# A change to a kernel

A Trainium2 kernel in raw Bass. Each change is traced through the code before it is run; then its result is given, and at the end why.

## The inputs

From the reference program:

~~~python
D_MODEL = 1024
BATCH = 1
SEQ = 256
DEPTH = 1
D_MIX = D_MODEL
N_GROUPS = 4
GROUP_W = D_MIX // N_GROUPS
A_HEADS = 4
A_QK_DIM = GROUP_W // A_HEADS // 2
A_V_DIM = 2 * A_QK_DIM
B_HEADS = 4
B_HEAD_DIM = GROUP_W // B_HEADS
MOBA_BLOCK = 256
MOBA_TOPK = 3
C_HEADS = 4
C_V_DIM = GROUP_W // C_HEADS
C_K_DIM = C_V_DIM // 2
GLA_RANK = 16
GLA_TAU = 16.0
GLA_CHUNK = 64
D_WIDTH = GROUP_W
D_BLOCKS = 4
D_BLOCK_DIM = D_WIDTH // D_BLOCKS
CONV_W = 4
LRU_C = 8.0
N_EXPERTS = 32
TOP_K = 4
D_FF = D_MODEL
SWIGLU_ALPHA = 1.702
SWIGLU_LIMIT = 7.0
MOE_BLOCK = 128
Q_BLOCK = 128
EPS = 1e-6
A_Q = A_HEADS * 2 * A_QK_DIM
A_K = A_HEADS * 2 * A_QK_DIM
A_V = A_HEADS * A_V_DIM
B_Q = GROUP_W
B_K = GROUP_W
B_V = GROUP_W
C_Q = C_HEADS * C_K_DIM
C_K = C_HEADS * C_K_DIM
C_V = C_HEADS * C_V_DIM
C_G = GLA_RANK
C_R = C_HEADS * C_V_DIM
D_X = D_WIDTH
D_G = D_WIDTH
D_IN = A_Q + A_K + A_V + B_Q + B_K + B_V + C_Q + C_K + C_V + C_G + C_R + D_X + D_G
DEPTH_2 = 2
SSD_EXPAND = 2
def setup_inputs(seed=0):
    out = dict(first_inputs(seed))
    for name, value in second_inputs(seed + 1).items():
        if name != "x":
            out[name + "_2"] = value
    return out
def setup_inputs(seed=0):
    import zlib
    import numpy as np
    out = dict(_drawn_inputs(seed))
    spreads = {}
    factors = {'a_q_gain': 4.051,
     'a_k_gain': 4.673,
     'a_lam_k1': 3.68,
     'a_lam_q2': 200.0,
     'a_out_gain': 3.04,
     'b_q_gain': 8.0,
     'b_k_gain': 8.0,
     'c_b_g': 3.78,
     'c_out_gain': 4.027,
     'd_conv_b': 2.675,
     'd_b_a': 30.257,
     'd_b_x': 8.0,
     'router_b': 2.974,
     'exp_b_up': 8.0,
     'exp_b_down': 8.0,
     'ffn1_post_g_2': 3.593,
     'mix_post_g_2': 2.726,
     'ssd_d_2': 4.616,
     'ssd_norm_g_2': 3.051,
     's5_lambda_re_2': 64.0,
     's5_lambda_im_2': 24.496,
     's5_b_re_2': 34.368,
     's5_b_im_2': 35.064,
     's5_c_re_2': 34.488,
     's5_c_im_2': 34.488,
     's5_log_step_2': 25.68,
     'ffn2_pre_g_2': 4.119,
     'ffn2_post_g_2': 16.505}
    for name, (base, spread) in spreads.items():
        noise = np.random.default_rng([zlib.crc32(name.encode()), seed]).standard_normal(out[name].shape)
        drawn = base * np.exp(spread * noise) if base else spread * noise
        out[name] = __import__('jax').numpy.asarray(drawn.astype(out[name].dtype))
    for name, factor in factors.items():
        out[name] = (out[name] * factor).astype(out[name].dtype)
    return out
~~~

## The kernel

This version passes the check below. Parts that the changes do not touch are left out, as marked.

~~~python
from contextlib import ExitStack
import concourse.bass as bass
from concourse import mybir
P = 128
D = 1024
TOK = 256
TT = TOK // P
KT = D // P
W = 256
SLOTS = 6
TILES12 = 12 // SLOTS
NE = 32
TOPK = 4
BT = 64
OVER = 16
NB = NE + OVER
ESLOTS = 6
# ... lines 18 to 43 left out
NV1 = _n
# ... lines 45 to 50 left out
NV2 = _n
NV2A = V2["conv_w"]
def build(nc, a, out, upto=99):
    ctx = ExitStack()
    with ctx:
        def sb(name, shape, dt=F32):
            return ctx.enter_context(nc.sbuf_tensor(name, shape, dt))
        sems = {}
        def sem(name):
            if name not in sems:
                sems[name] = ctx.enter_context(nc.semaphore(name))
            return sems[name]
# ... lines 63 to 65 left out
        ffn_buf = sb("ffn_buf", [P, 2048])
        hidden = ffn_buf[:, 0:1024].rearrange("p (a b c) -> p a b c", b=2, c=W)
        gated = ffn_buf[:, 1024:2048].rearrange("p (a b c) -> p a b c", b=2, c=W)
        post_gain = sb("post_gain", [P, D])
        ident = sb("ident", [P, P])
# ... lines 71 to 78 left out
        itmp = sb("itmp", [P, P + 4 + NB], I32)
        vec1 = sb("vec1", [P, NV1])
        vec2 = sb("vec2", [P, NV2])
        small = sb("small", [P, 256])
        AW = 21568 + 12288
        with nc.sbuf_tensor("arena", [P, AW], F32) as arena:
            pass
        with ExitStack() as second:
            def alias(name, n, dt=F32):
                return second.enter_context(nc.sbuf_tensor(name, [P, n], dt))
# ... lines 89 to 103 left out
        def view(at, *shape, of=arena):
            n = 1
            for s in shape:
                n *= s
            assert at + n <= of.shape[1], (at, shape)
            v = of[:, at:at + n]
            if len(shape) == 2:
                v = v.rearrange("p (a b) -> p a b", b=shape[1])
            elif len(shape) == 3:
                v = v.rearrange("p (a b c) -> p a b c", b=shape[1], c=shape[2])
            return v
        def col(t, c):
            return t[:, c:c + 1]
        def bank(b, *shape):
            v = ps[:, b, :]
            n = 1
            for s in shape:
                n *= s
            v = v[:, 0:n]
            if len(shape) == 2:
                v = v.rearrange("p (a b) -> p a b", b=shape[1])
            elif len(shape) == 3:
                v = v.rearrange("p (a b c) -> p a b c", b=shape[1], c=shape[2])
            return v
        uT = view(0, KT, TOK)
        mean32 = view(33728, P)
        w_ready = [sem(f"w_ready{s}") for s in range(SLOTS)]
        w_used = sem("w_used")
        def load_tile(sp, T, rnd, src, by_rows=False):
# ... lines 133 to 135 left out
            sp.wait_ge(w_used, number + 1)
            sp.sem_inc(sem("slots_taken"), 1)
            if by_rows:
                dst = ring[:, s, :].rearrange("p (j n) -> p j n", n=D)
                src = src.rearrange("(j p) n -> p j n", p=P)
            else:
                dst = ring[:, s, :].rearrange("p (k n) -> p k n", n=W)
                src = src.rearrange("(k p) n -> p k n", p=P)
            sp.dma_start(dst, src).then_inc(w_ready[s], 16)
        def load_slot(sp, T, rnd, src, width=None):
            s = T % SLOTS
            rounds = rnd + T // SLOTS
            sp.wait_ge(w_used, rounds * SLOTS + s + 1)
            sp.sem_inc(sem("slots_taken"), 1)
            dst = ring[:, s, :] if width is None else ring[:, s, :].rearrange("p (j n) -> p j n", n=width)
            sp.dma_start(dst, src).then_inc(w_ready[s], 16)
# ... lines 152 to 160 stand in the diff
            sp.sem_inc(w_ready[s], 16)
        def landed(pe, T, rnd):
            pe.wait_ge(w_ready[T % SLOTS], (rnd + T // SLOTS + 1) * 16)
        def multiplied(eng, T, rnd):
            eng.wait_ge(w_used, (rnd + T // SLOTS + 1) * SLOTS + T % SLOTS + 1)
# ... lines 166 to 172 left out
        T_WOUT1 = T_ADA2 + 16
        T_MOE = T_WOUT1 + 4
# ... lines 175 to 203 left out
        def sp_program(sp):
            sp.sem_inc(w_used, SLOTS)
# ... lines 206 to 220 left out
                T += 1
            if upto < 2:
# ... lines 223 to 247 stand in the diff
            with sp.Fori(0, nl) as li:
                r = li * ROUNDS + (blocks - NE)
# ... lines 250 to 282 left out
        def pre_norm_act(act):
# ... lines 284 to 287 left out
            nc.scalar.activation(ss[:, 2:4], ss[:, 0:2], ACT.Sqrt, bias=eps, scale=1.0 / D).then_inc(
# ... lines 289 to 302 left out
        def post_norm_act(act, half, p, done):
            bias, scale = (eps_half, 4.0 / D) if half else (eps, 1.0 / D)
            for t in range(TT):
# ... lines 306 to 311 left out
                nc.scalar.activation(ss[:, 2 + t:3 + t], ss[:, t:t + 1], ACT.Sqrt, bias=bias, scale=scale).then_inc(
# ... lines 313 to 323 left out
        def rms_act(act, n):
            for t in range(TT):
# ... lines 326 to 331 left out
                nc.scalar.activation(ss[:, 2 + t:3 + t], ss[:, t:t + 1], ACT.Sqrt, bias=eps, scale=1.0 / D).then_inc(
# ... lines 333 to 351 left out
        def mix_u_act(act, n, gain, shift=None):
            for k in (2, 3, 6, 7):
                src = turned(act, n, k)
                nc.scalar.activation(uT[:, k, :], src, ACT.Identity, bias=shift(k) if shift else zero,
                                     scale=gain(k)).then_inc(sem("u_bank57"), 1)
# ... lines 357 to 366 left out
        def feature_tile(pe, T, rnd, b, rhs, part=None, strip=None):
# ... lines 368 to 377 left out
            return ins.then_inc(w_used, 1)
# ... lines 379 to 383 left out
        def split_upper(act, li, s, T, rnd):
# ... lines 385 to 387 left out
            nc.scalar.activation(MWH[s % 2], ring[:, T % SLOTS, :], ACT.Copy).then_inc(sem("split_upper"), 1)
        def split_lower(dve, li, s, T):
            dve.wait_ge(sem("split_upper"), li * NSPLIT + s + 1)
            nc.vector.tensor_tensor(MWL[s % 2], ring[:, T % SLOTS, :], MWH[s % 2].bitcast(F32),
                                    ALU.subtract).then_inc(w_used, 1)
        def split_feature_tile(pe, s, T, rnd, b, uh, ul, part=None):
# ... lines 394 to 418 left out
        def token_tile(pe, T, rnd, outs, lhs):
# ... lines 420 to 425 left out
            return ins.then_inc(w_used, 1)
        def constants(pool):
# ... lines 428 to 437 left out
            g.affine_select(out=ident[:], in_=ident[:], compare_op=ALU.not_equal, fill=1.0, base=0,
                            pattern=[[-1, P]], channel_multiplier=1)
            g.affine_select(out=mask_qk[:], in_=mask_qk[:], compare_op=ALU.is_ge, fill=NEG, base=0,
                            pattern=[[-1, P]], channel_multiplier=1)
            g.affine_select(out=tri[:, 0:P], in_=tri[:, 0:P], compare_op=ALU.is_ge, fill=0.0, base=0,
                            pattern=[[1, P]], channel_multiplier=-1)
# ... lines 444 to 452 left out
                pool.drain()
# ... lines 454 to 459 stand in the diff
            nc.vector.tensor_scalar(itmp[:, P + 1:P + 2], itmp[:, P:P + 1], 4, None, ALU.arith_shift_right)
            dve.drain()
            nc.vector.tensor_scalar(itmp[:, P + 1:P + 2], itmp[:, P + 1:P + 2], 1, None, ALU.bitwise_and)
# ... lines 463 to 466 left out
        stage = view(20480, P)
# ... lines 468 to 476 left out
        WT = view(11776, 8, 384)
# ... lines 478 to 490 stand in the diff
            cnt = 0
            def rows(name, src, n):
                nonlocal cnt
                dma(stage[V1[name]:V1[name] + n, :], src).then_inc(s, 16)
# ... lines 495 to 505 left out
            for name, n in (("a_q_gain", 32), ("a_k_gain", 32), ("b_q_gain", 64), ("b_k_gain", 64),
                            ("a_out_gain", 64), ("c_out_gain", 64)):
                for j in range(P // n):
                    r = V1[name]
                    dma(stage[r:r + 1, j * n:(j + 1) * n], a[name]).then_inc(s, 16)
# ... lines 511 to 523 left out
            dma(router, a["router_w"][0].rearrange("(k p) n -> p k n", p=P)).then_inc(s, 16)
            dma(routb, bcast(a["router_b"])).then_inc(s, 16)
# ... lines 526 to 537 left out
            nc.vector.memset(small[:, 254:255], 0.0).then_inc(sem("stage_used"), 1)
            nc.vector.memset(one, 1.0).then_inc(sem("zeroed"), 1)
# ... lines 540 to 547 stand in the diff
            nc.vector.tensor_tensor(mod_cols(0, 0, 16).rearrange("p (q c) -> p q c", c=4), ps[:, 0:4, 0:4],
                                    vec1[:, b:b + 16].rearrange("p (q c) -> p q c", c=4), ALU.add)
            mod_gain(dve, 0)
        def mod_gain(dve, half):
            dve.drain()
            g = V1[("norm1_g", "norm2_g")[half]]
            nc.vector.scalar_tensor_tensor(out=mod_cols(half, 8), in0=mod_cols(half, 8), scalar=1.0,
                                           in1=vec1[:, g:g + 8], op0=ALU.add, op1=ALU.mult).then_inc(
# ... lines 556 to 572 left out
        def mod_slice(pe, T, b, k):
# ... lines 574 to 578 left out
            ins.then_inc(w_used, 1)
# ... lines 580 to 598 left out
        def mod_pe(pe):
            pe.sem_inc(sem("tile_mm"), 1)
            pe.wait_ge(sem("cond_ready"), 1)
            for k in range(KT):
                mod_slice(pe, T_ADA + k, 0, k)
                if k == 5:
# ... lines 605 to 613 stand in the diff
        NF = len(WIN1_FEATURE)
        NCK = TOK // 64
# ... lines 616 to 687 left out
        def gla_out_pe(pe):
# ... lines 689 to 704 left out
            pe.sem_inc(e_used, ESLOTS - FREE_SLOTS)
# ... lines 706 to 761 left out
            ins.then_inc(sem("heads_out_raw"), 1)
        def v_token(dve, n, b, j):
# ... lines 764 to 770 stand in the diff
            act.drain()
            nc.scalar.activation(clam[:, 2:4], clam[:, 2:4], ACT.Ln, bias=one).then_inc(sem("lru_outputs"), 1)
# ... lines 773 to 791 left out
            nc.scalar.activation(E, E, ACT.Exp).then_inc(sem("decay_exps"), 1)
            act.wait_ge(sem("lam_sums"), 1)
            nc.scalar.activation(lam[:, 0:2], lam[:, 0:2], ACT.Exp).then_inc(sem("qk_rms"), 1)
            act.wait_ge(sem("lru_inputs"), 1)
            nc.scalar.activation(OC2, RG[:, 0, :, :], ACT.Tanh, scale=-1.0)
            nc.scalar.activation(OC, RG[:, 0, :, :], ACT.Exp).then_inc(sem("lru_outputs"), 1)
# ... lines 798 to 899 left out
        def attention_dve(dve):
            def read(r):
# ... lines 902 to 914 left out
                scale = (32 if r < 2 else 64) ** -0.5
# ... lines 916 to 959 left out
        def attention_act(act):
            for r in range(3):
                S, nmx, sums = S_of[r % 2], nmx_of[r % 2], sums_of[r % 2]
                act.wait_ge(sem("row_max"), r + 1)
                scale = (32 if r < 2 else 64) ** -0.5
                for q, c in ((0, slice(0, P)), (1, slice(P, 384))):
                    for i in range(4):
                        j = 4 * q + i
                        ins = nc.scalar.activation(S[:, i, c], S[:, i, c], ACT.Exp, bias=nmx[:, j:j + 1],
                                                   scale=scale, accum_out=sums[:, j:j + 1])
# ... lines 970 to 1055 left out
        def wout1_pe(pe):
# ... lines 1057 to 1069 left out
            ins.then_inc(w_used, 1)
            for n in range(1, 4):
# ... lines 1072 to 1079 left out
                ins.then_inc(w_used, 1)
# ... lines 1081 to 1087 left out
        def wout1_dve(dve):
            for t in range(TT):
                if t:
                    multiplied(dve, T_WOUT1 + 3, 0)
                else:
                    dve.wait_ge(sem("y_half"), 1)
                nc.vector.tensor_tensor(xn[:, t, :], y_ps[:, t, :], gmod[:, 0, :], ALU.mult)
# ... lines 1095 to 1108 stand in the diff
            pool.wait_ge(sem("x_new"), 2)
            by_half = a["exp_b_up"][0].rearrange("e (g h n) -> h e g n", g=2, h=2)
            for q in range(4):
                pool.dma_start(b_rows[32 * q:32 * q + 32], by_half[q // 2]).then_inc(sem("moe_small_in"), 16)
            pool.dma_start(b_down[0:NE, :], a["exp_b_down"][0]).then_inc(sem("moe_small_in"), 16)
        MOE_SMALL_IN = 16 * 5
        def blocks_of(eng):
            eng.wait_ge(sem("blocks"), 1)
            return eng.value_load(itmp[0:1, P + 3:P + 4], min_val=NE, max_val=NB)
        def router_pe(pe):
            for t in range(TT):
                for k in range(KT):
                    if t == 0:
                        u_strip(pe, 1, k)
                    ins = nc.tensor.matmul(bank(1, TT, NE)[:, t, :], uT[:, k, t * P:(t + 1) * P], router[:, k, :],
                                           start=(k == 0), stop=(k == KT - 1))
            ins.then_inc(sem("router_mm"), 1)
            for t in range(TT):
# ... lines 1127 to 1133 stand in the diff
            nc.tensor.matmul(o[:, 0, :], tri[:, 0:P], m[:, 0, :], start=True, stop=True)
            nc.tensor.matmul(o[:, 1, :], tri[:, P:2 * P], m[:, 0, :], start=True, stop=False)
            nc.tensor.matmul(o[:, 1, :], tri[:, 0:P], m[:, 1, :], start=False, stop=True)
            nc.tensor.matmul(o[:, 2, :], tri[:, P:2 * P], m[:, 0, :], start=True, stop=False)
            nc.tensor.matmul(o[:, 2, :], tri[:, P:2 * P], m[:, 1, :], start=False, stop=True).then_inc(
                sem("router_mm"), 1)
# ... lines 1140 to 1142 left out
            ins.then_inc(sem("router_mm"), 1)
            pe.wait_ge(sem("router_step"), 4)
            pe.wait_ge(sem("moe_small_in"), MOE_SMALL_IN)
            for t in range(TT):
                for h in range(2):
                    nc.tensor.matmul(ps[:, 2 * t + h, :], gT[0:NE, t * P:(t + 1) * P],
                                     b_down[0:NE, 512 * h:512 * h + 512], start=True, stop=False,
                                     skip_group_check=True)
# ... lines 1151 to 1157 stand in the diff
            nc.vector.memset(halves, 0.0)
            nc.vector.memset(rank[:, :, NE:], -1.0)
# ... lines 1160 to 1166 stand in the diff
            for h in range(2):
                nc.vector.memset(halves[64 * h:64 * h + 64, 64 * h:64 * h + 64], 1.0)
            nc.vector.tensor_copy(lane, itmp[:, P + 2:P + 3])
            dve.drain()
            nc.vector.tensor_scalar(owner[:, 0:NE], iota_t[:, 0:NE], lane, None, ALU.is_equal)
            dve.wait_ge(sem("moe_small_in"), MOE_SMALL_IN)
            nc.vector.tensor_copy(b_parts, b_rows)
            dve.drain()
            for h in range(2):
                lo = slice(64 * h + 32, 64 * h + 64)
                nc.vector.tensor_tensor(b_parts[lo], b_rows[lo], b_parts[lo].bitcast(F32), ALU.subtract)
            dve.wait_ge(sem("router_mm"), 1)
            nc.vector.tensor_tensor(L, bank(1, TT, NE), routb.unsqueeze(1).to_broadcast([P, TT, NE]), ALU.add)
            dve.drain()
            for t in range(TT):
                nc.vector.max(m8[:, t, :], L[:, t, :])
# ... lines 1183 to 1200 left out
            nc.vector.tensor_tensor(R[:, 1, :, :], R[:, 1, :, :], R[:, 2, :, :], ALU.add).then_inc(
# ... lines 1202 to 1206 left out
            nc.vector.tensor_reduce(rs[:, :, 1:2], gates, AX, ALU.add)
            dve.drain()
            nc.vector.reciprocal(rs[:, :, 2:3], rs[:, :, 1:2])
            dve.drain()
# ... lines 1211 to 1217 stand in the diff
            nc.vector.tensor_scalar(more[:, 0, :], o[:, TT, :], float(BT), None, ALU.is_gt)
            for k in (1, 2):
                nc.vector.tensor_scalar(more[:, k, :], o[:, TT, :], float((k + 1) * BT), None, ALU.is_gt)
# ... lines 1221 to 1224 left out
            nc.vector.tensor_tensor(more[:, 0, :], more[:, 0, :], more[:, 2, :], ALU.add)
            dve.drain()
            nc.vector.tensor_tensor_scan(more[:, 1, :], R[:, 4, 0, :], more[:, 0, :], 0.0, ALU.mult, ALU.add)
            dve.drain()
# ... lines 1229 to 1235 stand in the diff
            each = iota_t[:, 0:OVER].unsqueeze(2).to_broadcast([P, OVER, NE])
            nc.vector.tensor_tensor(past, until, each, ALU.is_le)
# ... lines 1238 to 1250 left out
            nc.vector.tensor_scalar(of[:, 2, :], of[:, 2, :], float(BT), None, ALU.mult).then_inc(sem("blocks"), 1)
# ... lines 1252 to 1262 left out
        def passes_mm(out_, wh, wl, xh, xl, w_is_lhs, start, stop, skip):
            for n, (w_, x_) in enumerate(((wh, xh), (wh, xl), (wl, xh))):
                ins = nc.tensor.matmul(out_, w_ if w_is_lhs else x_, x_ if w_is_lhs else w_,
# ... lines 1266 to 1286 stand in the diff
            def pick():
                for k in range(KT):
# ... lines 1289 to 1292 left out
            def up_slice(w, k):
                for g, b in ((0, B_GATE), (1, B_LIN)):
                    for h in range(2):
                        cs = slice(D * g + HALF * h, D * g + HALF * h + HALF)
                        ins = nc.tensor.matmul(ps[BT * h:BT * h + BT, b, :], xe[:, k, :], w[:, cs], start=False,
                                               stop=(k == KT - 1), skip_group_check=True)
                    if k == KT - 1 and g == 0:
                        ins.then_inc(sem("expert_up"), 1)
                return ins
# ... lines 1302 to 1314 left out
                return ins
            blocks = blocks_of(pe)
# ... lines 1317 to 1323 stand in the diff
                    nc.tensor.matmul(bank((B_GATE, B_LIN)[g], HALF), pick_bias, b_parts[:, g, :], start=True, stop=False,
# ... lines 1325 to 1332 stand in the diff
                        up_slice(ring[:, T % SLOTS, :], k).then_inc(w_used, 1)
                pe.wait_ge(sem("sel_g_ready"), b + 1)
# ... lines 1335 to 1340 left out
                pe.wait_ge(sem("y_copied"), b + 1)
# ... lines 1342 to 1348 stand in the diff
                pe.wait_ge(sem("picked_read"), b + 2)
                for c in range(4):
# ... lines 1351 to 1356 stand in the diff
            return blocks - NE
        def experts_act(act):
            def copy_picked(count):
                act.wait_ge(sem("picked"), count)
                nc.scalar.activation(xe, bank(B_PICK, KT, BT), ACT.Copy).then_inc(sem("picked_read"), 1)
            blocks = blocks_of(act)
            copy_picked(1)
            with act.Fori(0, blocks) as b:
                act.wait_ge(sem("expert_gate"), b + 1)
                nc.scalar.activation(X_sig, X_gate, ACT.Sigmoid, scale=1.702).then_inc(sem("expert_sigmoid"), 1)
                copy_picked(b + 2)
                act.wait_ge(sem("hidden_turned"), b + 1)
                nc.scalar.activation(hidden_t.rearrange("p c h n -> p (c h n)"), bank(B_GATE, HALF), ACT.Copy).then_inc(
                    sem("hidden_t"), 1)
                act.wait_ge(sem("put_mm"), b + 1)
                nc.scalar.activation(scat, bank(B_TURN, TOK), ACT.Copy).then_inc(sem("scat_ready"), 1)
                multiplied(act, T_MOE + SLOTS - 1, b)
                nc.scalar.activation(y_sb, bank(B_PICK, HALF), ACT.Copy).then_inc(sem("y_copied"), 1)
            return blocks - NE
        def experts_dve(dve):
# ... lines 1377 to 1382 left out
            def choose_bias(b):
                v.tensor_scalar(pick_bias, halves, owner[:, b], None, ALU.mult).then_inc(sem("bias_ready"), 1)
            blocks = blocks_of(dve)
# ... lines 1386 to 1391 stand in the diff
                choose(bass.ds(b + 1, 1))
# ... lines 1393 to 1399 left out
                v.tensor_scalar(X_gate, bank(B_GATE, HALF), 7.0, None, ALU.min).then_inc(sem("expert_gate"), 1)
                multiplied(dve, T_MOE + KT - ESLOTS - 1, b)
                v.tensor_scalar(X_lin, bank(B_LIN, HALF), 7.0, -7.0, ALU.min, ALU.max)
                dve.drain()
# ... lines 1404 to 1410 stand in the diff
        Xtok = view(29760, TT, 2 * D)
# ... lines 1412 to 1417 left out
        stage_b = view(20608, P)
# ... lines 1419 to 1423 left out
        step = small[:, 144:176]
# ... lines 1425 to 1438 left out
        def layer_loads(pool, li):
# ... lines 1440 to 1442 left out
            pool.sem_inc(sem("slots_taken"), 1)
# ... lines 1444 to 1450 left out
            dma(stage_b[0:96, :], a["ssd_conv_w_2"][li].rearrange("k (r p) -> (k r) p", p=P)).then_inc(s, 16)
            dma(stage_b[96:128, :], a["s5_lambda_im_2"][li].rearrange("(j g) n -> j (g n)", g=2)).then_inc(s, 16)
            at = 0
            for name in ("ssd_dt_bias_2", "ssd_a_log_2", "ssd_d_2", "s5_log_step_2"):
                n = a[name].shape[1]
                dma(stage_c[:, at:at + n], bcast(a[name][bass.ds(li, 1), :])).then_inc(s, 16)
# ... lines 1457 to 1459 left out
            pool.sem_inc(sem("slots_taken"), 1)
# ... lines 1461 to 1474 left out
        def post_gain_load(pool, p, src):
            if not isinstance(p, int):
                pool.wait_ge(sem("x_new"), p + 3)
                pool.sem_inc(sem("slots_taken"), 1)
            pool.dma_start(post_gain[:], bcast(src)).then_inc(sem("post_gain_in"), 16)
# ... lines 1480 to 1490 stand in the diff
            for g in range(2):
# ... lines 1492 to 1499 left out
        def layer_start_act(act, li):
            act.wait_ge(sem("stage_in"), (li + 1) * STAGE_IN)
            nc.scalar.activation(a_neg, stage_c[:, 32:64], ACT.Exp).then_inc(sem("a_exp"), 1)
# ... lines 1503 to 1520 left out
        def ffn_down_pe(pe, T, T0, rnd, count, par, last):
            multiplied(pe, T, rnd)
            pe.wait_ge(sem("hidden_parts"), count)
# ... lines 1524 to 1563 left out
        def ffn_first_upper(act, T0, r):
            landed(act, T0, r)
            nc.scalar.activation(WH[0], ring[:, T0 % SLOTS, :], ACT.Copy).then_inc(sem("tile_upper"), 1)
        def ffn_first_lower(dve, T0, r, nf):
            dve.wait_ge(sem("tile_upper"), nf * NT + 1)
            nc.vector.tensor_tensor(WL[0], ring[:, T0 % SLOTS, :], WH[0].bitcast(F32), ALU.subtract).then_inc(w_used, 1)
# ... lines 1570 to 1599 left out
        def ffn_dve(dve, T0, r, nf, n, gain, extra=None):
            v = nc.vector
            def lower(idx, count, T):
                dve.wait_ge(sem("tile_upper"), nf * NT + count + 1)
                v.tensor_tensor(WL[idx % 3], ring[:, T % SLOTS, :], WH[idx % 3].bitcast(F32), ALU.subtract
                                ).then_inc(w_used, 1)
# ... lines 1606 to 1631 left out
        TURN = 6.283185
# ... lines 1633 to 1651 left out
        lam_re = vec2[:, V2["lam_re"]:V2["lam_re"] + 32]
# ... lines 1653 to 1658 left out
        def s5_params_dve(dve, li):
            v = nc.vector
            dve.wait_ge(sem("s5_in"), (li + 1) * S5_IN)
            for k in range(2):
# ... lines 1663 to 1681 stand in the diff
            v.tensor_scalar(c_cos, c_half, -2.0, 1.0, ALU.mult, ALU.add)
            dve.drain()
            v.tensor_tensor(c_fr, c_tanh, c_cos, ALU.mult)
# ... lines 1685 to 1691 stand in the diff
            v.tensor_tensor(c_t2, lam_im, lam_im, ALU.mult)
            dve.drain()
            v.tensor_tensor(c_t1, c_t1, c_t2, ALU.add)
# ... lines 1695 to 1713 left out
            def blocks(m):
# ... lines 1715 to 1733 left out
            v.tensor_tensor(blocks(pair_C[0]), t4[0], t4[1], ALU.add)
            v.tensor_tensor(blocks(pair_C[1]), t4[2], t4[3], ALU.subtract)
# ... lines 1736 to 1748 stand in the diff
            s5_u(act, r, 1)
            s5_u(act, r, 2)
# ... lines 1751 to 1759 left out
        def s5_turned(act, li, i, dst):
            for k in range(4):
                act.wait_ge(sem("s5_turned"), li * 13 + 4 * i + k + 1)
                ins = nc.scalar.activation(dst[k // 2][:, 4 * (k % 2):4 * (k % 2) + 4, :], bank(4 + k, 4, P), ACT.Copy,
                                           scale=-1.0 if i == 0 and k >= 2 else 1.0)
# ... lines 1765 to 1862 left out
        def s5_angles(dve, li, g, t):
# ... lines 1864 to 1874 left out
        def s5_dve(dve, li):
# ... lines 1876 to 1922 left out
        def s5_tables(act, li, g):
# ... lines 1924 to 1930 stand in the diff
            nc.scalar.activation(sin_t[k], phase, ACT.Sin, scale=TURN)
            for o in range(4):
                mag = tile_cols(c_t4, g)[:, o, :].unsqueeze(2).to_broadcast([P, 2, TC])
# ... lines 1934 to 1938 left out
            nc.scalar.activation(cos_t[k], cos_t[k], ACT.Copy, bias=1.0, scale=-2.0).then_inc(
                sem("s5_tables"), 1)
        def s5_act(act, li, r):
# ... lines 1942 to 2146 left out
        def ssd_dve(dve, li, r):
# ... lines 2148 to 2176 left out
            def scale(g):
# ... lines 2178 to 2241 left out
        def ssd_act(act, li, r):
# ... lines 2243 to 2255 left out
            for u in range(8):
# ... lines 2257 to 2266 left out
                nc.scalar.activation(M, M, ACT.Exp, scale=-1.0).then_inc(sem("decayed"), 1)
# ... lines 2268 to 2296 left out
        block = ctx.enter_context(nc.Block())
# ... lines 2298 to 2317 left out
        def _(act):
# ... lines 2319 to 2331 left out
            if upto >= 3:
                for li in range(LAYERS):
                    r = li * ROUNDS + extra
                    def gains(name):
                        return lambda k: col(vec2, V2[name] + k)
                    if li == 0:
# ... lines 2338 to 2344 stand in the diff
                    rms_act(act, li * 3 + 3)
                    mix_u_act(act, li * 3 + 3, gains("mix_pre_g"))
# ... lines 2347 to 2360 left out
        def _(dve):
# ... lines 2362 to 2372 left out
            if upto >= 2:
                rms_dve(dve, 1)
# ... lines 2375 to 2380 stand in the diff
                for li in range(LAYERS):
# ... lines 2382 to 2401 left out
        def _(pe):
# ... lines 2403 to 2410 left out
            if upto >= 3:
                with pe.Fori(0, LAYERS) as li:
# ... lines 2413 to 2423 left out
                    for n in range(NPAD):
                        landed(pe, L_PAD + n, r)
                        multiplied(pe, L_PAD + n - 1, r)
                        pe.sem_inc(w_used, 1)
# ... lines 2428 to 2441 left out
~~~

## The check

Each version is built for the chip and then run in the instruction-level simulator with its race detector on. The run must end, and the outputs must be finite and agree with the reference within bounds. A version can fail by a data race, a semaphore race, a deadlock, NaN or inf, wrong values, a read of memory that it has not written, or a refusal by the build. The simulator fills memory that was never written with NaN and refuses most reads of bytes that still belong to an earlier tile.

## Change 1, to the kernel above

~~~diff
--- before.py
+++ after.py
@@ -152,9 +152,13 @@
         EAT = 21440
         e_ready = [sem(f"e_ready{s}") for s in range(ESLOTS)]
         e_used = sem("e_used")
+        o_ready = [sem(f"o_ready{s}") for s in range(ESLOTS)]
         FREE_SLOTS = 4
+        PAIRS = NE // 2 - 1
         def eslot(k):
             return view(EAT + 2048 * k, 2048)
+        def oslot(k):
+            return ffn_buf[:] if k == 5 else view(8192 + 2048 * k, 2048)
         def skip_tile(sp, T, rnd):
             s = T % SLOTS
             sp.wait_ge(w_used, (rnd + T // SLOTS) * SLOTS + s + 1)
@@ -223,25 +227,39 @@
                 return
             up = a["exp_w_up"].rearrange("a e k n -> (a e) k n")
             dn = a["exp_w_down"].rearrange("a e k n -> (a e) k n")
-            def block_loads(b, e):
-                for k in range(KT):
-                    if k < ESLOTS:
-                        sp.wait_ge(e_used, b * ESLOTS + k + 1)
-                        sp.sem_inc(sem("slots_taken"), 1)
-                        sp.dma_start(eslot(k), up[e, k * P:(k + 1) * P, :]).then_inc(e_ready[k], 16)
+            def up_loads(count, e, odd):
+                for k in range(ESLOTS):
+                    if count is None:
+                        sp.wait_ge(w_used, (T_WOUT1 + 3) // SLOTS * SLOTS + SLOTS + (T_WOUT1 + 3) % SLOTS + 1)
                     else:
-                        load_slot(sp, T_MOE + k - ESLOTS, b, up[e, k * P:(k + 1) * P, :])
+                        sp.wait_ge(e_used, count + k + 1)
+                    sp.sem_inc(sem("slots_taken"), 1)
+                    dst, landed_at = (oslot(k), o_ready[k]) if odd else (eslot(k), e_ready[k])
+                    sp.dma_start(dst, up[e, k * P:(k + 1) * P, :]).then_inc(landed_at, 16)
+            def late_loads(b, e):
+                for k in range(ESLOTS, KT):
+                    load_slot(sp, T_MOE + k - ESLOTS, b, up[e, k * P:(k + 1) * P, :])
                 for c in range(4):
                     rows = dn[e].rearrange("(h c p) n -> c p h n", h=2, c=4)[c]
                     load_slot(sp, T_MOE + KT - ESLOTS + c, b, rows, D)
             sp.sem_inc(e_used, FREE_SLOTS)
-            with sp.Fori(0, NE) as b:
-                block_loads(b, b)
+            up_loads(0, 0, False)
+            late_loads(0, 0)
+            up_loads(None, 1, True)
+            with sp.Fori(0, PAIRS - 1) as i:
+                up_loads(i * (2 * ESLOTS) + ESLOTS, i * 2 + 2, False)
+                late_loads(i * 2 + 1, i * 2 + 1)
+                up_loads(i * (2 * ESLOTS) + 2 * ESLOTS, i * 2 + 3, True)
+                late_loads(i * 2 + 2, i * 2 + 2)
+            up_loads((NE - 3) * ESLOTS, NE - 2, False)
+            late_loads(NE - 3, NE - 3)
+            late_loads(NE - 2, NE - 2)
             blocks = blocks_of(sp)
             sp.wait_ge(sem("blocks"), 2)
-            with sp.If(blocks > NE):
-                with sp.Fori(NE, blocks) as b:
-                    block_loads(b, sp.value_load(itmp[0:1, bass.ds(b + (P + 4), 1)], min_val=0, max_val=NE - 1))
+            with sp.Fori(NE - 1, blocks) as b:
+                e = sp.value_load(itmp[0:1, bass.ds(b + (P + 4), 1)], min_val=0, max_val=NE - 1)
+                up_loads(b * ESLOTS, e, False)
+                late_loads(b, e)
             if upto < 3:
                 return
             nl = LAYERS
@@ -454,6 +472,7 @@
             g.memset(reset64[:].rearrange("p (c t) -> p c t", t=64)[:, :, 0:1], 0.0)
             g.iota(itmp[:, 0:P], pattern=[[1, P]], base=0, channel_multiplier=0)
             g.iota(itmp[:, P:P + 1], pattern=[[0, 1]], base=0, channel_multiplier=1)
+            g.iota(itmp[:, P + 3 + NE:P + 4 + NE], pattern=[[0, 1]], base=NE - 1, channel_multiplier=0)
             pool.drain()
             g.tensor_copy(iota_t[:], itmp[:, 0:P]).then_inc(sem("consts"), 1)
         def glmask_dve(dve):
@@ -478,13 +497,12 @@
         S_of = (view(6144, 4, 384), view(14848, 4, 384))
         yT = view(16384, KT, TOK)
         hid_flat = ffn_buf[:, 0:1024]
-        gat_flat = ffn_buf[:, 1024:2048]
         wg2 = hid_flat[:, 0:128]
         wcg = hid_flat[:, 128:256].rearrange("p (k n) -> p k n", n=16)
         wbd = hid_flat[:, 256:768].rearrange("p (w t n) -> p w t n", w=2, t=2)
         lamv = hid_flat[:, 768:896].rearrange("p (a b) -> p a b", b=32)
-        router = gat_flat[:, 0:256].rearrange("p (k n) -> p k n", n=NE)
-        routb = gat_flat[:, 256:288]
+        router = view(20992, KT, NE)
+        routb = view(21248, NE)
         def small_loads_1(pool):
             dma = pool.dma_start
             s = sem("vec1_in")
@@ -540,8 +558,8 @@
         def mod_cols(half, k, n=8):
             return modc[:, 16 * half + k:16 * half + k + n]
         def mod_first_dve(dve):
-            dve.wait_ge(sem("vec1_turned"), 1)
-            nc.vector.tensor_copy(vec1[:, 0:NV1], bank(1, P)[:, 0:NV1]).then_inc(sem("vec1_copied"), 1)
+            dve.wait_ge(sem("vec_turned"), 1)
+            nc.vector.tensor_copy(vec1[:, 0:NV1], bank(1, P)[:, 0:NV1]).then_inc(sem("vec_copied"), 1)
             dve.drain()
             b = V1["sh0"]
             dve.wait_ge(sem("mod_turned"), 1)
@@ -605,9 +623,9 @@
                     pe.wait_ge(sem("consts"), 1)
                     rms_pe(pe, 0)
             pe.wait_ge(sem("vec1_in"), VEC1_IN)
-            nc.tensor.transpose(bank(1, P), stage, ident[:]).then_inc(sem("vec1_turned"), 1)
+            nc.tensor.transpose(bank(1, P), stage, ident[:]).then_inc(sem("vec_turned"), 1)
             pe.wait_ge(sem("mod_rows"), 1)
-            pe.wait_ge(sem("vec1_copied"), 1)
+            pe.wait_ge(sem("vec_copied"), 1)
             mod_turn(pe, 0, 0, 0, 16).then_inc(sem("mod_turned"), 1)
         col1 = {n: vec1[:, V1[n]:V1[n] + 1] for n in V1}
         glow = view(20608, TOK)
@@ -764,7 +782,7 @@
             multiplied(dve, T_WIN1 + NF + n, 0)
             nc.vector.tensor_copy(V_tok[:, j, :, :], bank(b, 2, W)).then_inc(sem("v_tok"), 1)
         def win1_act(act):
-            act.wait_ge(sem("vec1_copied"), 1)
+            act.wait_ge(sem("vec_copied"), 1)
             nc.scalar.activation(clam[:, 0:2], lamc, ACT.Abs)
             act.drain()
             nc.scalar.activation(clam[:, 2:4], clam[:, 0:2], ACT.Exp, scale=-1.0)
@@ -1095,14 +1113,14 @@
                 dve.drain()
                 nc.vector.tensor_tensor(x[:, t, :], x[:, t, :], xn[:, t, :], ALU.add).then_inc(
                     sem(("x_half", "x_new")[t]), 1)
-        b_down = view(13312, D)
-        b_rows = view(12288, 2, 512)
+        b_down = post_gain
+        b_rows = view(18432, 2, 512)
         b_parts = u_upper[:, 0:1024].rearrange("p (g n) -> p g n", g=2)
         pick_bias = u_upper[:, 1024:1152]
-        L = view(14336, TT, NE)
-        R = view(14400, 5, TT, NE)
-        gates = view(14720, TT, NE)
-        gT = view(14848, TOK)
+        L = view(3200, TT, NE)
+        R = view(3264, 5, TT, NE)
+        gates = view(3584, TT, NE)
+        gT = view(3648, TOK)
         m8 = small[:, 100:116].rearrange("p (t n) -> p t n", t=2)
         rs = small[:, 116:124].rearrange("p (t n) -> p t n", t=2)
         def moe_small_loads(pool):
@@ -1127,7 +1145,7 @@
                 for k in range(KT):
                     ins = nc.tensor.transpose(bank(4 + 2 * t + k // 4, 4, P)[:, k % 4, :],
                                               uT[:, k, t * P:(t + 1) * P], ident[:])
-            ins.then_inc(sem("h_turned"), 1)
+            ins.then_inc(sem("router_mm"), 1)
             pe.wait_ge(sem("router_step"), 2)
             m = R[:, 1, :, :]
             o = bank(3, TT + 1, NE)
@@ -1151,7 +1169,7 @@
         def router_act(act):
             act.wait_ge(sem("router_step"), 1)
             nc.scalar.activation(R[:, 0, :, :], R[:, 0, :, :], ACT.Exp).then_inc(sem("h_rows"), 1)
-            act.wait_ge(sem("h_turned"), 1)
+            act.wait_ge(sem("router_mm"), 2)
             nc.scalar.activation(xn.rearrange("p a b -> p (a b)"), ps[:, 4:8, :].rearrange("p a b -> p (a b)"),
                                  ACT.Copy).then_inc(sem("h_rows"), 1)
         def router_dve(dve):
@@ -1160,7 +1178,6 @@
             nc.vector.memset(gate[:, :, NE:], 0.0)
             nc.vector.memset(owner[:, NB:], 0.0)
             nc.vector.memset(scat, 0.0)
-            nc.vector.memset(y_sb, 0.0).then_inc(sem("y_copied"), 1)
             nc.vector.memset(small[:, 248:249], 0.0).then_inc(sem("scat_ready"), 1)
             nc.vector.tensor_scalar(itmp[:, P + 2:P + 3], itmp[:, P:P + 1], NE - 1, None, ALU.bitwise_and)
             dve.drain()
@@ -1211,7 +1228,7 @@
             nc.vector.tensor_tensor(gates, gates, rs[:, :, 2:3].to_broadcast([P, TT, NE]), ALU.mult).then_inc(
                 sem("router_step"), 1)
             dve.drain()
-            dve.wait_ge(sem("router_mm"), 2)
+            dve.wait_ge(sem("router_mm"), 3)
             o = bank(3, TT + 1, NE)
             nc.vector.tensor_tensor(rank[:, :, 0:NE], o[:, 0:TT, :], R[:, 1, :, :], ALU.mult)
             nc.vector.tensor_copy(gate[:, :, 0:NE], gates)
@@ -1229,7 +1246,7 @@
             nc.vector.tensor_scalar(more[:, 3, 0:1], more[:, 1, NE - 1:NE], float(NE), None, ALU.add)
             dve.drain()
             nc.vector.tensor_copy(itmp[:, P + 3:P + 4], more[:, 3, 0:1]).then_inc(sem("blocks"), 1)
-            dve.wait_ge(sem("router_mm"), 3)
+            dve.wait_ge(sem("router_mm"), 4)
             nc.vector.tensor_copy(gT[0:NE, :], bank(2, TOK)[0:NE, :]).then_inc(sem("router_step"), 1)
         def overflow_dve(dve):
             until = more[:, 1, :].unsqueeze(1).to_broadcast([P, OVER, NE])
@@ -1266,21 +1283,21 @@
                                        start=start and n == 0, stop=stop and n == 2, skip_group_check=skip)
             return ins
         HALF = 512
-        xe = view(6144, KT, BT)
-        sel = view(6656, TT, BT)
-        sel_g = view(6784, TT, 2, BT)
-        scat = view(7040, TOK)
-        y_sb = view(7296, HALF)
-        hidden_t = view(7808, 4, 2, BT)
-        X_gate, X_sig, X_lin, X_out = (view(8320 + HALF * k, HALF) for k in range(4))
-        rank = view(10368, TT, NB + 2)
-        gate = view(10468, TT, NB + 2)
-        owner = view(10568, NB + 2)
-        halves = view(10624, P)
-        past = view(10752, OVER, NE)
-        part = view(11264, OVER, NE)
-        more = view(11776, 4, NE)
-        of = view(11904, 4, OVER)
+        X_gate, X_lin, X_sig = (view(HALF * k, HALF) for k in range(3))
+        hidden_t = view(2 * HALF, 4, 2, BT)
+        xe = view(3 * HALF, KT, BT)
+        rank = view(6144, TT, NB + 2)
+        gate = view(6244, TT, NB + 2)
+        owner = view(6344, NB + 2)
+        halves = view(6400, P)
+        past = view(6528, OVER, NE)
+        part = view(7040, OVER, NE)
+        more = view(7552, 4, NE)
+        of = view(7680, 4, OVER)
+        sel = view(7744, TT, BT)
+        scat = view(7872, TOK)
+        y_sb = view(18432, HALF)
+        sel_g = view(18944, TT, 2, BT)
         lane = small[:, 124:125]
         B_GATE, B_LIN, B_PICK, B_TURN = 4, 5, 6, 7
         def experts_pe(pe):
@@ -1317,7 +1334,7 @@
             pe.wait_ge(sem("h_rows"), 2)
             pe.wait_ge(sem("sel_ready"), 1)
             pick()
-            with pe.Fori(0, blocks) as b:
+            def block(b, loads, odd):
                 pe.wait_ge(sem("picked_read"), b + 1)
                 pe.wait_ge(sem("bias_ready"), b + 1)
                 for g in range(2):
@@ -1325,8 +1342,8 @@
                                      skip_group_check=True)
                 for k in range(KT):
                     if k < ESLOTS:
-                        pe.wait_ge(e_ready[k], (b + 1) * 16)
-                        up_slice(eslot(k), k).then_inc(e_used, 1)
+                        pe.wait_ge(o_ready[k] if odd else e_ready[k], loads * 16)
+                        up_slice(oslot(k) if odd else eslot(k), k).then_inc(e_used, 1)
                     else:
                         T = T_MOE + k - ESLOTS
                         landed(pe, T, b)
@@ -1342,7 +1359,7 @@
                 pick()
                 pe.wait_ge(sem("expert_hidden"), b + 1)
                 for c in range(4):
-                    ins = nc.tensor.transpose(bank(B_GATE, 4, P)[:, c, :], X_out[:, c * P:(c + 1) * P], ident[:])
+                    ins = nc.tensor.transpose(bank(B_GATE, 4, P)[:, c, :], X_lin[:, c * P:(c + 1) * P], ident[:])
                 ins.then_inc(sem("hidden_turned"), 1)
                 put_back(False).then_inc(sem("put_mm"), 1)
                 pe.wait_ge(sem("hidden_t"), b + 1)
@@ -1351,6 +1368,11 @@
                     T = T_MOE + KT - ESLOTS + c
                     landed(pe, T, b)
                     down_slice(wrows(T), c).then_inc(w_used, 1)
+            with pe.Fori(0, PAIRS) as i:
+                block(i * 2, i + 1, False)
+                block(i * 2 + 1, i + 1, True)
+            with pe.Fori(NE - 2, blocks) as b:
+                block(b, b - (NE - 3 - PAIRS), False)
             pe.wait_ge(sem("y_copied"), blocks + 1)
             pe.wait_ge(sem("scat_ready"), blocks + 1)
             put_back(True).then_inc(sem("moe_out"), 1)
@@ -1386,6 +1408,7 @@
             dve.sem_inc(sem("sel_g_turned"), 1)
             choose(slice(0, 1))
             choose_bias(slice(0, 1))
+            v.memset(y_sb, 0.0).then_inc(sem("y_copied"), 1)
             overflow_dve(dve)
             with dve.Fori(0, blocks) as b:
                 dve.wait_ge(sem("picked"), b + 1)
@@ -1404,7 +1427,7 @@
                 v.scalar_tensor_tensor(out=X_lin, in0=X_lin, scalar=1.0, in1=X_gate, op0=ALU.add, op1=ALU.mult)
                 dve.drain()
                 dve.wait_ge(sem("expert_sigmoid"), b + 1)
-                v.tensor_tensor(X_out, X_lin, X_sig, ALU.mult).then_inc(sem("expert_hidden"), 1)
+                v.tensor_tensor(X_lin, X_lin, X_sig, ALU.mult).then_inc(sem("expert_hidden"), 1)
                 choose_bias(bass.ds(b + 1, 1))
             return blocks - NE
         u5 = view(2048, KT, 2, TC)
@@ -1480,11 +1503,11 @@
         def layer_start_pe(pe, li):
             pe.wait_ge(sem("stage_in"), (li + 1) * STAGE_IN)
             nc.tensor.transpose(bank(6, P)[:, 0:NV2A], stage_a[0:NV2A, :], ident[0:NV2A, 0:NV2A])
-            nc.tensor.transpose(bank(7, P), stage_b, ident[:]).then_inc(sem("vec2_turned"), 1)
+            nc.tensor.transpose(bank(7, P), stage_b, ident[:]).then_inc(sem("vec_turned"), 1)
         def layer_start_dve(dve, li):
-            dve.wait_ge(sem("vec2_turned"), li + 1)
+            dve.wait_ge(sem("vec_turned"), li + 2)
             nc.vector.tensor_copy(vec2[:, 0:NV2A], bank(6, P)[:, 0:NV2A])
-            nc.vector.tensor_copy(vec2[:, NV2A:NV2], bank(7, P)).then_inc(sem("vec2_ready"), 1)
+            nc.vector.tensor_copy(vec2[:, NV2A:NV2], bank(7, P)).then_inc(sem("vec_copied"), 1)
         def layer_vectors_dve(dve, li):
             dve.wait_ge(sem("stage_in"), (li + 1) * STAGE_IN)
             nc.vector.tensor_copy(dt_bias, stage_c[:, 0:32])
@@ -1663,19 +1686,19 @@
                 ins = v.tensor_tensor(C_nat[k], C_nat[k],
                                       glmask[:].unsqueeze(1).unsqueeze(3).to_broadcast([P, 8, 2, 64]), ALU.mult)
             ins.then_inc(sem("s5_mats"), 1)
-            v.tensor_scalar(c_re, lam_re, -1e-4, None, ALU.min).then_inc(sem("s5_re"), 1)
-            dve.drain()
-            dve.wait_ge(sem("s5_step"), li + 1)
+            v.tensor_scalar(c_re, lam_re, -1e-4, None, ALU.min).then_inc(sem("s5_dve"), 1)
+            dve.drain()
+            dve.wait_ge(sem("s5_act"), li * 2 + 1)
             v.tensor_tensor(c_a, c_re, step, ALU.mult)
             v.tensor_tensor(c_th, lam_im, step, ALU.mult)
             dve.drain()
             v.tensor_scalar(c_t1, c_th, 1.0 / (2.0 * 3.141592653589793), None, ALU.mult)
             dve.drain()
             turns(dve, c_th, c_t1)
-            v.tensor_scalar(c_t2, c_th, 2.0, None, ALU.mult).then_inc(sem("s5_angles"), 1)
+            v.tensor_scalar(c_t2, c_th, 2.0, None, ALU.mult).then_inc(sem("s5_dve"), 1)
             dve.drain()
             turns(dve, c_t3, c_t2)
-            dve.wait_ge(sem("s5_trig"), li + 1)
+            dve.wait_ge(sem("s5_act"), li * 2 + 2)
             v.tensor_tensor(c_half, c_half, c_half, ALU.mult)
             v.scalar_tensor_tensor(out=c_tanh, in0=c_mag, scalar=1.0, in1=c_tanh, op0=ALU.add, op1=ALU.mult)
             dve.drain()
@@ -1685,7 +1708,7 @@
             v.tensor_tensor(c_fi, c_mag, c_sin, ALU.mult)
             v.tensor_tensor(c_ki, c_mag, c_sin, ALU.mult)
             v.tensor_tensor(c_kr, c_mag, c_cos, ALU.mult)
-            v.tensor_tensor(c_t4, c_mag, c_mag, ALU.mult).then_inc(sem("s5_decay"), 1)
+            v.tensor_tensor(c_t4, c_mag, c_mag, ALU.mult).then_inc(sem("s5_dve"), 1)
             dve.drain()
             v.scalar_tensor_tensor(out=c_fr, in0=c_half, scalar=-2.0, in1=c_fr, op0=ALU.mult, op1=ALU.add)
             v.tensor_tensor(c_t1, c_re, c_re, ALU.mult)
@@ -1736,13 +1759,13 @@
             dve.drain()
         B_pair = [w.rearrange("p o q t -> p (o q t)").rearrange("p (a b) -> p a b", b=32) for w in work[4:6]]
         def s5_params_act(act, li, r):
-            act.wait_ge(sem("s5_re"), li + 1)
-            nc.scalar.activation(step, step, ACT.Exp).then_inc(sem("s5_step"), 1)
-            act.wait_ge(sem("s5_angles"), li + 1)
+            act.wait_ge(sem("s5_dve"), li * 3 + 1)
+            nc.scalar.activation(step, step, ACT.Exp).then_inc(sem("s5_act"), 1)
+            act.wait_ge(sem("s5_dve"), li * 3 + 2)
             nc.scalar.activation(c_mag, c_a, ACT.Exp)
             nc.scalar.activation(c_tanh, c_a, ACT.Tanh, scale=0.5)
             nc.scalar.activation(c_half, c_th, ACT.Sin, scale=TURN / 2)
-            nc.scalar.activation(c_sin, c_th, ACT.Sin, scale=TURN).then_inc(sem("s5_trig"), 1)
+            nc.scalar.activation(c_sin, c_th, ACT.Sin, scale=TURN).then_inc(sem("s5_act"), 1)
             s5_u(act, r, 0)
             s5_turned(act, li, 0, C_T)
             s5_tables(act, li, 0)
@@ -1924,7 +1947,7 @@
             k = g % 2
             act.wait_ge(sem("s5_phase"), li * 4 + g + 1)
             if g == 0:
-                act.wait_ge(sem("s5_decay"), li + 1)
+                act.wait_ge(sem("s5_dve"), li * 3 + 3)
             if g > 1:
                 act.wait_ge(sem("s5_states"), li * UNITS + g - 1)
             nc.scalar.activation(cos_t[k], phase, ACT.Sin, scale=TURN / 2)
@@ -2338,7 +2361,7 @@
                         ffn_first_upper(act, L_FFN1, r)
                     load_sqrt()
                     rms_act(act, li * 3 + 2)
-                    act.wait_ge(sem("vec2_ready"), li + 1)
+                    act.wait_ge(sem("vec_copied"), li + 2)
                     ffn_act(act, L_FFN1, r, li * 2, li * 3 + 2, gains("ffn1_pre_g"), lambda: layer_start_act(act, li))
                     load_sqrt()
                     post_norm_act(act, True, li * 3, lambda: act.wait_ge(sem("tile_mm"), (li * 2 + 1) * NT + 1))
@@ -2375,6 +2398,7 @@
                 mix_u_dve(dve, 1, lambda k: col(modc, 24 + k), lambda k: col(modc, 16 + k))
                 router_dve(dve)
                 extra = experts_dve(dve)
+                dve.drain()
                 dve.wait_ge(sem("moe_out"), 1)
                 moe_residual_dve(dve)
             if upto >= 3:
~~~

### Trace

1. Hunks in order.
- Loads: `o_ready` (6 semaphores), `PAIRS` = 15, and `oslot(k)` at arena 8192+2048k, or `ffn_buf` for k=5. `block_loads` becomes `up_loads` and `late_loads`, with a paired loop.
- Constants: an iota writes 31 to `itmp[P+35]`.
- `router` and `routb` move to 20992 and 21248.
- `vec1_*` and `vec2_*` merge into `vec_turned` and `vec_copied`.
- `b_down` is `post_gain`; `b_rows` is at 18432; L, R, gates and gT are at 3200..3904.
- `h_turned` folds into `router_mm`, whose waits become 1, 2, 3, 4.
- The `y_sb` memset moves to `experts_dve`.
- Expert scratch moves to 0..2048, 6144..8128 and 18432..19200. `X_out` is gone; `X_lin` is updated in place.
- PE blocks run as 15 pairs and a tail loop.
- `s5_*` merge into `s5_dve` and `s5_act`. A `dve.drain()` comes before the `moe_out` wait.

2. Do the e_used counts match? SP adds 4 and PE adds `ESLOTS - FREE_SLOTS` = 2, so the base is 6. Slice k of block n leaves 6+6n+k+1.
- Expert 0 waits for k+1: k=4 and 5 need the PE's 2.
- In trip i, expert 2i+2 waits 12i+6+k+1, which is block 2i slice k, the previous user of eslot k.
- Expert 2i+3 waits 12i+12+k+1, which is block 2i+1, the previous user of oslot k.
- Trip 0 gives 7+k and 13+k. Trip 7 gives 91+k and 97+k for experts 16 and 17. Trip 13 loads 28 and 29.
- Expert 30 waits 174+k+1, which is block 28.
- b=31 waits 186+k+1, which is block 30. The counts are exact.

3. Do the PE's landed counts match? Even blocks 0, 2, ..., 28 wait e_ready at 1..15 loads, and odd blocks 1..29 wait o_ready at 1..15. The tail uses `b - (NE - 3 - PAIRS)` = b-14, so b=30 waits 16 and b=31 waits 17. SP issues 15 even loads (0..28), then 30, then 31. Each slot's next DMA follows the PE read that waited for the full 16, so two DMAs never share a slot's semaphore in flight. That is the rule the Trainium skill gives under "DMA: Bandwidth & Descriptors": only the full increment means the data landed.

4. Can SP block itself? Its order is up 0, late 0, up 1, then per trip up 2i+2, late 2i+1, up 2i+3, late 2i+2. Up 2 needs only block 0's first six slices. Late 1 needs block 0's ring slots, and late 0 is out. Up 3 needs block 1's slices, and both up 1 and late 1 are out. In the last trip up 29 needs block 27, whose late 27 is out. Then up 30 needs block 28, whose late 28 is out. Late 29 and late 30 follow, and up 31 needs block 30, all of it issued. `blocks` at 2 comes from `overflow_dve`, which runs before DVE's block loop, so no cycle forms.

5. Ring rounds: late tiles use T_MOE..T_MOE+5 with rnd = b, in order 0..30 and then 31 upward. PE increments w_used six times per block through `up_slice` k=6,7 and `down_slice`. This is unchanged.

6. Expert index for b=31: `itmp[P+4+31]` is P+35. The new iota writes columns `P+3+NE : P+4+NE`, the same column, with 31. It precedes `pool.drain()` and the `consts` increment. `itmp` has P+52 columns. DVE reads `iota_t` and itmp constants before it increments `blocks`, on which SP waits. Blocks 32 and up still read P+36 onward. With blocks at least 32, b=31 always runs, so dropping the `If` loses nothing.

7. First odd load: is 8192..18432 free? The wait is T+7 for T = T_WOUT1+3, which equals `multiplied` for that tile, the last wout1 tile. yT (16384..18432) is read by those matmuls. S (6144.. and 14848..) and WT (11776..) are attention data, dead by then. Old b_down, L, R, gates, X_*, rank and the rest have left this range. ffn_buf: wg2, wcg, wbd and lamv serve the mixer, and router has moved out. Later users in left-out lines cannot be excluded, but every printed one is earlier.

8. New scratch layout: X_gate 0..512, X_lin 512..1024, X_sig 1024..1536, hidden_t 1024..1536, xe 1536..2048. Does hidden_t over X_sig race? DVE's product reads X_sig and increments `expert_hidden`; PE waits for it, transposes and increments `hidden_turned`; ACT then writes hidden_t. The next Sigmoid waits `expert_gate` b+2, which follows `expert_up` of the next block, issued on PE after the down slices. ACT has also waited for `multiplied(act, T_MOE + SLOTS - 1, b)`. Closed.

9. X_lin in place: PE's transposes read it before `hidden_turned`. DVE rewrites it only after `multiplied(dve, T_MOE + KT - ESLOTS - 1, b)` of the next block, on PE after those transposes. X_gate is rewritten after DVE waited `expert_sigmoid`, so ACT's read is over. Overlap with uT: the router's PE reads of uT precede the pick, and both xe (after `picked`) and X_gate (after `expert_up`) follow that.

10. Packing: rank 6144..6244, gate ..6344, owner 6344..6394, halves 6400..6528, past ..7040, part ..7552, more ..7680, of ..7744, sel ..7872, scat ..8128. None reaches 8192. L 3200..3264... wait on R: TT*NE is 64, so L ends at 3264, R (320) at 3584, gates at 3648, gT at 3904. No overlap. b_parts and pick_bias take 1152 columns of u_upper, whose base is left out; a base of 2048 would end exactly at 3200.

11. y_sb (18432..18944) and sel_g (18944..19200) lie on b_rows (18432..19456). DVE alone reads b_rows, into b_parts, before the logits. The `sel_g` writes and the moved memset come later on DVE with many drains between. PE's first put waits `y_copied` at 1, given by that memset; ACT's increment needs block 0 finished, so the two cannot swap. b_rows's DMA waits `x_new` at 2, after DVE's residual that reads `gmod[:, 0, :]`.

12. b_down on `post_gain`: the DMA waits `x_new` at 2, and PE reads it in the router. Can a gain load overwrite it? With a register p, `post_gain_load` waits `x_new` at p+3, at least 3. If `x_new` 3 is the MoE residual, as the 2 here suggests, this is safe. With an int p there is no wait. Whether an int call exists, and where it stands relative to `moe_small_loads`, is in left-out lines. This stays open.

13. router_mm: PE increments logits 1, transposes 2, ranks 3, gT 4. DVE waits 1, ACT 2, DVE 3, DVE 4. All increments come from one in-order queue, as the TensorE page states for matmul completion.

14. vec_turned is 1 and then li+2; vec_copied likewise. s5_dve has three increments per layer, waited at 3li+1, +2, +3; s5_act has two. Each has a single producer, so no wait can be met early. Semaphores: 6 new. Removed are h_turned 1, vec 2, s5_dve 2 and s5_act 1, so also 6; the total is level.

15. router at 20992..21280 ends before EAT 21440 and clears stage (..20608) and glow (..20864). It is read only by the router.

16. Tail: the added `dve.drain()` orders DVE's last writes ahead of the residual. WH[0] for the first layer tile is placed in left-out lines, so its overlap with y_sb or scat cannot be judged.

17. Forecast: every printed count and lifetime closes. The riskiest new access is the b_down DMA into `post_gain`, guarded by `pool.wait_ge(sem("x_new"), 2)` before and p+3 after, with the int case unseen. A pass is more likely than not; the alternative is a data race there.

Verdict before the run: it passes the check (chance of passing: 73 in 100).

### Result

The version passed the check. It also gave the right result on a Trainium2 chip.

## Why change 1 passed

A near version failed with a data race:

~~~text
RaceCondition: Single-core race (core 0)
WRITE(arena) without proper synchronization with prior op READ(arena) which is DVE instruction #180, but this WRITE is only synchronized with DVE instructions through #179.
Prior Instruction I-4194 : DVE TensorTensor out=[dt.float32r@u_upper_set+65536:[[2048, 32], [1, 1024]]] in=[dt.float32@arena_set+1101824:[[33856, 32], [1, 1024]], dt.float32@u_upper_set+65536:[[2048, 32], [1, 1024]]] op=AluOpType.subtract 
Current Instruction I-4196 : DVE Memset out=[dt.float32@arena_set+18432:[[33856, 128], [1, 512]]] mode=Const constant=0  update:S[y_copied]++1
~~~

From that version to this one:

~~~diff
--- before.py
+++ after.py
@@ -1193,5 +1193,4 @@
                 lo = slice(64 * h + 32, 64 * h + 64)
                 nc.vector.tensor_tensor(b_parts[lo], b_rows[lo], b_parts[lo].bitcast(F32), ALU.subtract)
-            nc.vector.memset(y_sb, 0.0).then_inc(sem("y_copied"), 1)
             dve.wait_ge(sem("router_mm"), 1)
             nc.vector.tensor_tensor(L, bank(1, TT, NE), routb.unsqueeze(1).to_broadcast([P, TT, NE]), ALU.add)
@@ -1410,4 +1409,5 @@
             choose(slice(0, 1))
             choose_bias(slice(0, 1))
+            v.memset(y_sb, 0.0).then_inc(sem("y_copied"), 1)
             overflow_dve(dve)
             with dve.Fori(0, blocks) as b:
@@ -2399,4 +2399,5 @@
                 router_dve(dve)
                 extra = experts_dve(dve)
+                dve.drain()
                 dve.wait_ge(sem("moe_out"), 1)
                 moe_residual_dve(dve)
~~~

The tightest spot is `y_sb = view(18432, HALF)`, which lies on the first 512 columns of `b_rows = view(18432, 2, 512)`. In the near version, `memset(y_sb, 0.0)` directly followed the two `b_parts` subtractions on DVE, with no drain or wait between them.

The message names that pair. The read at `arena_set+1101824` is 32 × 33856 + 18432, so it starts at partition 32, column 18432. This is the h = 0 subtraction I-4194. The write is memset I-4196 at column 18432, synchronized only through DVE #179 while the read is #180.

The rule comes from the message: queue order alone does not order a DVE write after an earlier DVE read of the same bytes. The Trainium skill measures stale same-engine reads after writes.

In the passing version the memset comes after `choose_bias(slice(0, 1))`. The `dve.drain()` after the `L` addition, already in `router_dve`, stands between the pair. PE's `pe.wait_ge(sem("y_copied"), b + 1)` is still met at b = 0 by the memset, because ACT's first increment needs block 0's down slices, which PE issues after that wait.

The near version was stopped by the simulator; its effect on a chip is not run.

The trace in hindsight. Step 11 decided it: it found `y_sb` and `sel_g` on `b_rows` and closed the reuse by the "many drains between" and the moved memset, which is the pair the near version's message names. Its `y_copied` argument also holds.



Steps 2 and 3 recount correctly, including 174 for expert 30 and b-14 in the tail.

Steps 7, 12 and 16 rested on left-out lines, and step 10 guessed a base for `u_upper`. The message places `b_parts` at column 0 of `u_upper_set`, but not that set's place against the arena. The pass shows no race or wrong value from `b_down` on `post_gain` or from the layer's later reuse in the run made; it does not show the unseen lines.

To carry over. When scratch is moved onto a buffer that the same DVE program reads, check that a drain, or a semaphore wait that covers that read, stands between the last read and the first write of the new tenant, initial memsets included.
